# A change to a kernel

A Trainium2 kernel in Tile. Each change is traced through the code before it is run; then its result is given, and at the end why.

## The inputs

From the reference program:

~~~python
D_MODEL = 1024
BATCH = 1
SEQ = 2048
DEPTH = 1
GRID_W = 64
CTX_LEN = 256
N_MIXERS = 4
N_MOD = 6
EPS = 1e-6
FFN_HIDDEN = -(-8 * D_MODEL // (3 * 256)) * 256
GLA_HEADS = 4
GLA_QK = D_MODEL // 2
GLA_VD = D_MODEL
GLA_DK = GLA_QK // GLA_HEADS
GLA_DV = GLA_VD // GLA_HEADS
GLA_RANK = 16
GLA_GATE_NORM = 16.0
GLA_CHUNK = 64
GLA_IN = 2 * GLA_QK + GLA_VD + D_MODEL + 2 * GLA_RANK
HY_SHORT = 3
HY_BANDS = 16
HY_EMB = 1 + 2 * HY_BANDS
HY_FILTER_DIM = 64
HY_DECAY_TARGET = 1e-2
HY_FAST_DECAY = 0.3
HY_SLOW_DECAY = 1.5
ML_HEADS = 4
ML_INNER = 2 * D_MODEL
ML_DH = ML_INNER // ML_HEADS
ML_BLOCK = 4
ML_NBLOCKS = ML_INNER // ML_BLOCK
ML_CONV = 3
ML_CHUNK = 64
S5_GROUP = 16
S5_GROUPS = D_MODEL // S5_GROUP
S5_STATE = 64
S5_DT_MIN = 1e-3
S5_DT_MAX = 1e-1
N_GLA = (DEPTH + 3) // N_MIXERS
N_HY = (DEPTH + 2) // N_MIXERS
N_ML = (DEPTH + 1) // N_MIXERS
N_S5 = DEPTH // N_MIXERS
kernel_name = 'hybrid_gla_hyena_mlstm_s5_trunk'
~~~

The reference program's inputs, by name, type and shape:

~~~text
x: float32 [1, 2048, 1024]
c: float32 [1, 1024]
ctx: float32 [1, 256, 1024]
c_ctx: float32 [1024]
mod_w: float32 [1, 1024, 6144]
mod_b: float32 [1, 6144]
norm_g: float32 [1, 4, 1024]
ffn_w_in: float32 [1, 1024, 5632]
ffn_w_out: float32 [1, 2816, 1024]
gla_w_in: float32 [1, 1024, 3104]
gla_w_gate: float32 [1, 2, 16, 512]
gla_b_gate: float32 [1, 2, 512]
gla_norm_g: float32 [1, 256]
gla_w_out: float32 [1, 1024, 1024]
hy_w_in: float32 [0, 1024, 3072]
hy_conv_w: float32 [0, 3, 3072]
hy_conv_b: float32 [0, 3072]
hy_f_w1: float32 [0, 33, 64]
hy_f_b1: float32 [0, 64]
hy_f_w2: float32 [0, 64, 64]
hy_f_b2: float32 [0, 64]
hy_f_w3: float32 [0, 64, 2048]
hy_f_freq: float32 [0, 64]
hy_f_bias: float32 [0, 1024]
hy_w_out: float32 [0, 1024, 1024]
ml_w_in: float32 [0, 1024, 4096]
ml_conv_w: float32 [0, 3, 2048]
ml_conv_b: float32 [0, 2048]
ml_w_q: float32 [0, 512, 4, 4]
ml_w_k: float32 [0, 512, 4, 4]
ml_w_v: float32 [0, 512, 4, 4]
ml_w_gates: float32 [0, 2, 6144, 8]
ml_b_gates: float32 [0, 2, 8]
ml_norm_g: float32 [0, 2048]
ml_skip: float32 [0, 2048]
ml_w_out: float32 [0, 2048, 1024]
s5_lam_re: float32 [0, 2, 64, 64]
s5_lam_im: float32 [0, 2, 64, 64]
s5_log_dt: float32 [0, 2, 64]
s5_b_re: float32 [0, 64, 64, 16]
s5_b_im: float32 [0, 64, 64, 16]
s5_c_re: float32 [0, 64, 16, 64]
s5_c_im: float32 [0, 64, 16, 64]
s5_d: float32 [0, 1024]
s5_w_glu: float32 [0, 1024, 2048]
~~~

## The kernel

This version passes the check below. Parts that the changes do not touch are left out, as marked.

~~~python
from contextlib import ExitStack
import concourse.bass as bass
from concourse import mybir
from concourse.masks import make_identity
from concourse._compat import with_exitstack
F32 = mybir.dt.float32
F32R = mybir.dt.float32r
I32 = mybir.dt.int32
AF = mybir.ActivationFunctionType
ALU = mybir.AluOpType
PSUM = bass.MemoryType.PSUM
DRAM = bass.MemoryType.DRAM
D = 1024
S = 2048
SC = 256
F = 2816
H = 4
DK = 128
DV = 256
EPS = 1e-6
KT = D // 128
GT = 512
NG = S // GT
NC_ = S // 128
FT = F // 128
F_PARTS = ((0, 8), (8, 15), (15, 22))
@with_exitstack
def trunk(ctx, tc, x, cx, modw, cols, rows, consts, wqkr, wv, wglr, wgate, wout, w1, w2, out):
    nc = tc.nc
    sync = nc.sync
    st = nc.sync
    cst = ctx.enter_context(tc.tile_pool(name="cst", bufs=1))
    dram = ctx.enter_context(tc.tile_pool(name="dram", bufs=1, space=DRAM))
    q_d = [dram.tile([H, 128, GT], F32, name=f"q_d{g}") for g in range(NG)]
    k_d = [dram.tile([H, 128, GT], F32, name=f"k_d{g}") for g in range(NG + 1)]
    v_d = [dram.tile([4, 128, D], F32, name=f"v_d{g}") for g in range(NG + 1)]
    r_d = [dram.tile([KT, 128, GT], F32, name=f"r_d{g}") for g in range(NG)]
    h2_d = [dram.tile([KT, 128, GT], F32, name=f"h2_d{g}") for g in range(NG)]
    l1_d = [dram.tile([128, D], F32, name=f"l1_d{c}") for c in range(NC_)]
    op_d = [dram.tile([128, D], F32, name=f"op_d{c}") for c in range(NC_)]
    ub_d = [dram.tile([128, D], F32, name=f"ub_d{c}") for c in range(NC_)]
    qb_d = [dram.tile([128, H, 128], F32, name=f"qb_d{c}") for c in range(NC_)]
    ident = cst.tile([128, 128], F32, name="ident")
    make_identity(nc, ident)
    col = cst.tile([128, 100], F32, name="col")
    sync.dma_start(out=col, in_=cols)
    ones = cst.tile([128, 128], F32, name="ones")
    nc.gpsimd.memset(ones, 1.0)
    nhalf = cst.tile([128, 4], F32, name="nhalf")
    nc.gpsimd.memset(nhalf, -0.5)
    mcol = cst.tile([128, 3, 3, KT], F32, name="mcol")
    A_d = [dram.tile([1, D], F32, name=f"A_d{j}") for j in range(2)]
    lnDb = cst.tile([128, NC_ + 2, H, 2], F32, name="lnDb")
    fb = cst.tile([128, NC_, H], F32, name="fb")
    Tb = cst.tile([128, H, DV], F32, name="Tb")
    def split(src, hi, lo, e_hi="act"):
        if e_hi == "act":
            nc.scalar.copy(out=hi, in_=src)
        else:
            nc.vector.tensor_copy(out=hi, in_=src)
        nc.vector.tensor_sub(out=lo, in0=src, in1=hi.bitcast(F32))
    def rstd_of(pool, ss, n, width, tag):
        m = pool.tile([128, n], F32, name="m" + tag, tag="m" + tag, bufs=3)
        nc.gpsimd.tensor_scalar(out=m, in0=ss, scalar1=1.0 / width, scalar2=EPS, op0=ALU.mult, op1=ALU.add)
        rs = pool.tile([128, n], F32, name="r" + tag, tag="r" + tag, bufs=3)
        nc.gpsimd.tensor_tensor(out=rs, in0=m, in1=nhalf[:, 0:n], op=ALU.pow)
        return rs
    def mm3(ps, ahi, alo, bhi, blo, start, stop):
        nc.tensor.matmul(out=ps, lhsT=ahi, rhs=bhi, start=start, stop=False)
        nc.tensor.matmul(out=ps, lhsT=ahi, rhs=blo, start=False, stop=False)
        nc.tensor.matmul(out=ps, lhsT=alo, rhs=bhi, start=False, stop=stop)
    def norm_tile(pool, src, rtag):
        junk = pool.tile([128, D], F32, name="xh", tag="xh", bufs=4)
        ss = pool.tile([128, 1], F32, name="ss", tag="ss", bufs=3)
        nc.scalar.activation(out=junk, in_=src, func=AF.Square, accum_out=ss)
        rs = rstd_of(pool, ss, 1, float(D), rtag)
        nc.vector.tensor_scalar_mul(out=junk, in0=src, scalar1=rs[:, 0:1])
        return junk
    def transp_mod(psp, ptag, nb, xhs, k, dst, sc, sh):
        n = len(xhs)
        tp = psp.tile([128, 512], F32, name="tp", tag=ptag, bufs=nb)
        for t in range(n):
            nc.tensor.transpose(out=tp[:, 128 * t:128 * t + 128], in_=xhs[t][:, 128 * k:128 * k + 128], identity=ident)
        nc.scalar.activation(out=dst, in_=tp[:, 0:128 * n], func=AF.Identity, scale=sc, bias=sh)
    p1 = ExitStack()
    p1t = ExitStack()
    hk = p1t.enter_context(tc.tile_pool(name="hk", bufs=2, side="right"))
    wp = p1t.enter_context(tc.tile_pool(name="wp", bufs=2, side="right"))
    c1 = p1.enter_context(tc.tile_pool(name="c1", bufs=1))
    hp = p1.enter_context(tc.tile_pool(name="hp", bufs=2))
    def norm_rows(src, nt):
        xhs = []
        for t in range(nt):
            xt = hp.tile([128, D], F32, name="xt", tag="xt", bufs=2)
            sync.dma_start(out=xt, in_=src[128 * t:128 * t + 128, :])
            xhs.append(norm_tile(hp, xt, "a"))
        return xhs
    silu = cst.tile([128, 2, KT], F32, name="silu")
# ... lines 99 to 105 left out
    with tc.tile_pool(name="pro", bufs=1) as pro, tc.tile_pool(name="prop", bufs=1, space=PSUM) as prop:
        pm = [prop.tile([128, 512], F32, name=f"pm{n}") for n in range(3)]
        macc = [pro.tile([128, 512], F32, name=f"macc{a}") for a in range(2)]
        for k in range(KT):
            mw = pro.tile([128, 2048], F32, name="mw", tag="mw", bufs=4)
# ... lines 111 to 121 left out
            if k == 4:
                xh_ctx = norm_rows(cx, SC // 128)
        mrow = pro.tile([2, 1536], F32, name="mrow")
        for n in range(3):
            nc.scalar.copy(out=mrow[:, 512 * n:512 * n + 512], in_=pm[n][0:2, :])
        pmc = prop.tile([128, 16, 2], F32, name="pmc")
        pmd = prop.tile([128, 2, 4, 2], F32, name="pmd")
        for n in range(12):
            nc.tensor.transpose(out=pmc[:, n, :], in_=mrow[:, 128 * n:128 * n + 128], identity=ident[0:2, 0:2])
        for a in range(2):
            for n in range(4):
                nc.tensor.matmul(out=pmd[:, a, n, :], lhsT=macc[a][:, 128 * n:128 * n + 128], rhs=ones[:, 0:2], start=True, stop=True)
        for a in range(2):
            nc.vector.tensor_add(out=mcol[:, a, 0, :], in0=pmc[:, 0:8, a], in1=col[:, 16:24])
# ... lines 136 to 139 left out
    gp = p1.enter_context(tc.tile_pool(name="gp", bufs=1, reuse_waits="tile"))
    ps1 = p1t.enter_context(tc.tile_pool(name="ps1", bufs=1, space=PSUM, reuse_waits="tile"))
    psg = p1.enter_context(tc.tile_pool(name="psg", bufs=1, space=PSUM, reuse_waits="tile", side="right"))
    mask = [c1.tile([128, 128], I32, name=f"mask{z}") for z in range(2)]
    Mz = [c1.tile([128, 130], F32R, name=f"Mz{z}") for z in range(2)]
    Tf = gp.tile([128, H, DV], F32, name="Tf")
    wgl_hi = c1.tile([128, KT, 128], F32R, name="wgl_hi")
    wgl_lo = c1.tile([128, KT, 128], F32R, name="wgl_lo")
    glrS = [c1.tile([128, GT], F32R, name=f"glrS{i}") for i in range(2)]
    wg = [c1.tile([128, 512], F32R, name=f"wg{z}") for z in range(2)]
    def load_consts():
        ctf = hp.tile([128, D], F32, name="ctf", tag="xt", bufs=2)
        sync.dma_start(out=ctf[:, 0:516], in_=consts)
        for z in range(2):
            nc.vector.tensor_copy(out=mask[z], in_=ctf[:, 128 * z:128 * z + 128])
            nc.vector.tensor_copy(out=Mz[z], in_=ctf[:, 256 + 130 * z:256 + 130 * z + 130])
        lo = wgl_lo.rearrange("p k m -> p (k m)")
        t0 = hp.tile([128, D], F32, name="t0", tag="xt", bufs=2)
        sync.dma_start(out=t0, in_=wglr)
        split(t0, wgl_hi.rearrange("p k m -> p (k m)"), lo)
        for i in range(2):
            nc.vector.tensor_copy(out=glrS[i].rearrange("p (a b) -> p a b", b=128),
                                  in_=ones.unsqueeze(1).to_broadcast([128, 4, 128]))
        for z in range(2):
            t1 = hp.tile([128, D], F32, name="t1", tag="xt", bufs=2)
            sync.dma_start(out=t1[:, 0:512], in_=wgate[z])
            nc.vector.tensor_copy(out=wg[z], in_=t1[:, 0:512])
            nc.vector.tensor_sub(out=t1[:, 0:512], in0=t1[:, 0:512], in1=wg[z].bitcast(F32))
            nc.vector.tensor_scalar_mul(out=t1[:, 0:512], in0=t1[:, 0:512], scalar1=col[:, 99:100])
            nc.vector.scalar_tensor_tensor(out=wg[z], in0=wg[z].bitcast(F32), scalar=col[:, 98:99], in1=t1[:, 0:512],
                                           op0=ALU.mult, op1=ALU.add)
    def make_h(xhs, nt, a):
        hi = [hk.tile([128, GT], F32R, name="hhi", tag="hhi", bufs=10) for k in range(KT)]
        lo = [hk.tile([128, GT], F32R, name="hlo", tag="hlo", bufs=10) for k in range(KT)]
        n = 128 * nt
        for k in range(KT):
            hf = hp.tile([128, GT], F32, name="hf", tag="hf", bufs=2)
            transp_mod(ps1, "tp", 2, xhs, k, hf[:, 0:n], mcol[:, a, 1, k:k + 1], mcol[:, a, 0, k:k + 1])
            split(hf[:, 0:n], hi[k][:, 0:n], lo[k][:, 0:n], "dve")
        return hi, lo
    def load_w(src, tag, wpool, width=1024):
        nb = 5 if tag else 3
        w = wpool.tile([128, width], F32, name="wf" + tag, tag="wf" + tag, bufs=2)
        sync.dma_start(out=w, in_=src)
        hi = wpool.tile([128, width], F32R, name="whi" + tag, tag="whi" + tag, bufs=nb)
        lo = wpool.tile([128, width], F32R, name="wlo" + tag, tag="wlo" + tag, bufs=nb)
        split(w, hi, lo)
        return hi, lo
    ev = [0]
    def evac(dst, src):
        ev[0] += 1
        if ev[0] % 2:
            nc.scalar.copy(out=dst, in_=src)
        else:
            nc.vector.tensor_copy(out=dst, in_=src)
    def col_proj(src, h, n, dst):
        whi, wlo = load_w(src, "", wp)
        ps = ps1.tile([128, 512], F32, name="pj", tag="pj", bufs=2)
        for k in range(KT):
            mm3(ps[:, 0:n], whi[:, 128 * k:128 * k + 128], wlo[:, 128 * k:128 * k + 128], h[0][k][:, 0:n], h[1][k][:, 0:n],
                k == 0, k == KT - 1)
        sb = hk.tile([128, GT], F32, name="stg", tag="stg", bufs=2)
        evac(sb[:, 0:n], ps[:, 0:n])
        st.dma_start(out=dst, in_=sb[:, 0:n])
    def proj_v(h, g, dq, tp, cache):
        if dq not in cache or g == NG - 1:
            cache[dq] = [load_w(wv[dq, kh], "", wp) for kh in range(2)]
        pieces = cache[dq]
        ps = ps1.tile([128, 2, 256], F32, name="pj", tag="pj", bufs=2)
        for t2 in range(2):
            t = 2 * tp + t2
            for k in range(KT):
                whi, wlo = pieces[k // 4]
                ks = slice(256 * (k % 4), 256 * (k % 4) + 256)
                mm3(ps[:, t2, :], h[0][k][:, 128 * t:128 * t + 128], h[1][k][:, 128 * t:128 * t + 128],
                    whi[:, ks], wlo[:, ks], k == 0, k == KT - 1)
        sb = hk.tile([128, 2, 256], F32, name="stg", tag="stg", bufs=2)
        evac(sb, ps)
        for t2 in range(2):
            st.dma_start(out=v_d[g][2 * tp + t2, :, 256 * dq:256 * dq + 256], in_=sb[:, t2, :])
    def proj_glr(h, n, i):
        ps = ps1.tile([128, 512], F32, name="pj", tag="pj", bufs=2)
        for k in range(KT):
            mm3(ps[:, 0:n], wgl_hi[:, k, :], wgl_lo[:, k, :], h[0][k][:, 0:n], h[1][k][:, 0:n], k == 0, k == KT - 1)
        nc.vector.tensor_copy(out=glrS[i][0:96, 0:n], in_=ps[0:96, 0:n])
        nc.vector.tensor_sub(out=glrS[i][32:64, 0:n], in0=ps[32:64, 0:n], in1=glrS[i][32:64, 0:n].bitcast(F32))
    prev = {"lnDf": None}
    def gla_stages(g, i, c, first):
        is_ctx = g == NG
        gc = (NC_ + c) if is_ctx else 4 * g + c
        e = {}
        def gtile(shape, name):
            return psg.tile(shape, F32, name=name, tag="ga", bufs=4)
        def s0():
            e["kc"] = gp.tile([128, H, 128], F32, name="kc", tag="kc", bufs=1)
            sync.dma_start(out=e["kc"], in_=k_d[g][:, :, 128 * c:128 * c + 128].rearrange("h p t -> p h t"))
            if not is_ctx:
                e["qc"] = gp.tile([128, H, 128], F32, name="qc", tag="qc", bufs=1)
                sync.dma_start(out=e["qc"], in_=q_d[g][:, :, 128 * c:128 * c + 128].rearrange("h p t -> p h t"))
            e["vc"] = gp.tile([128, D], F32, name="vc", tag="vc", bufs=1)
            sync.dma_start(out=e["vc"], in_=v_d[g][c])
            e["g"] = []
            for z in range(2):
                pre = gtile([128, 512], "pre")
                nc.tensor.matmul(out=pre, lhsT=glrS[i][:, 128 * c:128 * c + 128], rhs=wg[z], start=True, stop=True)
                ab = gp.tile([128, 512], F32, name="ab", tag="ab", bufs=2)
                nc.scalar.activation(out=ab, in_=pre, func=AF.Abs)
                nc.scalar.activation(out=ab, in_=ab, func=AF.Exp, scale=-1.0)
                nc.scalar.activation(out=ab, in_=ab, func=AF.Ln, bias=1.0)
                nc.vector.scalar_tensor_tensor(out=ab, in0=pre, scalar=0.0, in1=ab, op0=ALU.min, op1=ALU.subtract)
                ghi = gp.tile([128, 512], F32R, name="ghi", tag="ghi", bufs=2)
                glo = gp.tile([128, 512], F32R, name="glo", tag="glo", bufs=2)
                split(ab, ghi, glo, "dve")
                e["g"].append((ghi, glo))
        def s1():
            e["ks"], e["qs"] = [], []
            for z in range(2):
                ghi, glo = e["g"][z]
                eq = gp.tile([128, H, 128], F32, name="eq", tag="eq", bufs=2) if not is_ctx else None
                ek = gp.tile([128, H, 128], F32, name="ek", tag="ek", bufs=2)
                lnD = gp.tile([128, H, 2], F32, name="lnDf", tag="lnDf", bufs=2) if z == 0 else lnDb[:, gc]
                last = 127 if z == 0 else 0
                for hh in range(2):
                    B = gtile([128, 2, 130], "B")
                    for h2 in range(2):
                        h = 2 * hh + h2
                        nc.tensor.matmul(out=B[:, h2, :], lhsT=ghi[:, 128 * h:128 * h + 128], rhs=Mz[z], start=True, stop=False)
                        nc.tensor.matmul(out=B[:, h2, :], lhsT=glo[:, 128 * h:128 * h + 128], rhs=Mz[z], start=False, stop=True)
                    hs = slice(2 * hh, 2 * hh + 2)
                    nc.scalar.activation(out=ek[:, hs, :], in_=B[:, :, 0:128], func=AF.Exp, scale=-1.0)
                    if not is_ctx:
                        nc.scalar.activation(out=eq[:, hs, :], in_=B[:, :, 0:128], func=AF.Exp)
                    nc.vector.tensor_copy(out=lnD[:, hs, 0:1], in_=B[:, :, 128:129])
                    nc.vector.tensor_copy(out=lnD[:, hs, 1:2], in_=B[:, :, last:last + 1])
                nc.vector.tensor_mul(out=ek, in0=e["kc"], in1=ek)
                e["ks"].append(ek)
                if not is_ctx:
                    nc.vector.scalar_tensor_tensor(out=eq, in0=e["qc"], scalar=DK ** -0.5, in1=eq, op0=ALU.mult, op1=ALU.mult)
                    e["qs"].append(eq)
                    if z == 1:
                        st.dma_start(out=qb_d[gc], in_=eq)
                if z == 0:
                    if prev["lnDf"] is not None:
                        fz = gp.tile([128, H], F32, name="fz", tag="fz", bufs=2)
                        nc.vector.tensor_add(out=fz, in0=prev["lnDf"][:, :, 1], in1=lnD[:, :, 0])
                        nc.scalar.activation(out=fz, in_=fz, func=AF.Exp)
                        e["fz"] = fz
                    prev["lnDf"] = lnD
            e["vhi"] = gp.tile([128, D], F32R, name="vhi", tag="vhi", bufs=1)
            e["vlo"] = gp.tile([128, D], F32R, name="vlo", tag="vlo", bufs=1)
            split(e["vc"], e["vhi"], e["vlo"])
        def s2():
            e["pm"] = []
            if not is_ctx:
                for z in range(2):
# ... lines 295 to 297 left out
                    p = gp.tile([128, H, 128], F32, name=f"p{z}", tag="ab", bufs=2)
# ... lines 299 to 302 left out
            for z in range(2):
# ... lines 304 to 306 left out
                khi = gp.tile([128, H, 128], F32R, name="khi", tag="khi", bufs=2)
                klo = gp.tile([128, H, 128], F32R, name="klo", tag="klo", bufs=2)
                split(kt, khi, klo)
                e["kt"].append((khi, klo))
            if not is_ctx:
                nc.vector.tensor_add(out=e["pm"][0], in0=e["pm"][0], in1=e["pm"][1])
                e["phi"] = gp.tile([128, H, 128], F32R, name="phi", tag="phi", bufs=1)
                e["plo"] = gp.tile([128, H, 128], F32R, name="plo", tag="plo", bufs=1)
                split(e["pm"][0], e["phi"], e["plo"], "dve")
                e["qhi"] = gp.tile([128, H, 128], F32R, name="qhi", tag="qhi", bufs=1)
                e["qlo"] = gp.tile([128, H, 128], F32R, name="qlo", tag="qlo", bufs=1)
                split(e["qs"][0], e["qhi"], e["qlo"], "dve")
                e["shi"] = gp.tile([128, H, DV], F32R, name="shi", tag="shi", bufs=1)
                e["slo"] = gp.tile([128, H, DV], F32R, name="slo", tag="slo", bufs=1)
# ... lines 321 to 325 left out
        def s3():
            vhi, vlo = e["vhi"], e["vlo"]
            for z in range(2):
                khi, klo = e["kt"][z]
                if z == 1 and not (is_ctx and c == 0):
                    ub = gp.tile([128, H, DV], F32, name="ub", tag="ub", bufs=1)
                for hh in range(2):
                    U = gtile([128, 2, DV], "U")
# ... lines 334 to 350 left out
                if z == 1:
                    if is_ctx and c == 1:
                        fx = gp.tile([128, H], F32, name="fx", tag="fx", bufs=1)
                        nc.vector.tensor_add(out=fx, in0=lnDb[:, NC_ + 1, :, 1], in1=lnDb[:, NC_, :, 0])
                        nc.scalar.activation(out=fx, in_=fx, func=AF.Exp)
                        for h in range(H):
                            nc.vector.scalar_tensor_tensor(out=Tb[:, h, :], in0=ub[:, h, :], scalar=fx[:, h:h + 1],
                                                           in1=Tb[:, h, :], op0=ALU.mult, op1=ALU.add)
                    elif not is_ctx:
                        st.dma_start(out=ub_d[gc], in_=ub.rearrange("p h v -> p (h v)"))
            if is_ctx:
                return
            osb = gp.tile([128, H, DV], F32, name="osb", tag="osb", bufs=1)
            for hh in range(2):
                o = gtile([128, 2, DV], "o")
                for h2 in range(2):
                    h = 2 * hh + h2
                    vs = slice(DV * h, DV * h + DV)
                    mm3(o[:, h2, :], e["phi"][:, h, :], e["plo"][:, h, :], vhi[:, vs], vlo[:, vs], True, False)
                    mm3(o[:, h2, :], e["qhi"][:, h, :], e["qlo"][:, h, :], e["shi"][:, h, :], e["slo"][:, h, :], False, True)
                nc.scalar.copy(out=osb[:, 2 * hh:2 * hh + 2, :], in_=o)
            st.dma_start(out=op_d[gc], in_=osb.rearrange("p h v -> p (h v)"))
        return [s0, s1, s2, s3]
    def proj_units(g, h, n):
        u = []
        glr = lambda: proj_glr(h, n, 1 if g == NG else g % 2)
        if g != NG:
            u.append(glr)
        cache = {}
        for hd in range(H):
            u.append(lambda hd=hd: col_proj(wqkr[4 + hd], h, n, k_d[g][hd][:, 0:n]))
        uq = [lambda hd=hd: col_proj(wqkr[hd], h, n, q_d[g][hd]) for hd in range(H)]
        if g == NG - 1:
            u += uq
            for tp in range(2):
                for dq in range(4):
                    u.append(lambda dq=dq, tp=tp: proj_v(h, g, dq, tp, cache))
        else:
            for dq in range(4):
                for tp in range(n // 256):
                    u.append(lambda dq=dq, tp=tp: proj_v(h, g, dq, tp, cache))
            if g != NG:
                u += uq
        if g != NG:
            for j in range(KT):
                u.append(lambda j=j: col_proj(wqkr[8 + j], h, GT, r_d[g][j]))
        else:
            u.append(glr)
        return u
    def mod_units():
        mp = hp
        us = []
        st8 = {}
        def accum(sg, k0):
            if k0 == 0:
                st8[sg] = mp.tile([128, D], F32, name="acc", tag="acc", bufs=1)
            acc = st8[sg]
            for k in range(k0, k0 + 1):
                mw = mp.tile([128, D], F32, name="xt", tag="xt", bufs=2)
                sync.dma_start(out=mw, in_=modw[128 * k:128 * k + 128, D * sg:D * sg + D])
                if k == 0:
                    nc.vector.tensor_scalar_mul(out=acc, in0=mw, scalar1=silu[:, 0, 0:1])
                else:
                    nc.vector.scalar_tensor_tensor(out=acc, in0=mw, scalar=silu[:, 0, k:k + 1], in1=acc,
                                                   op0=ALU.mult, op1=ALU.add)
        def finish(sg):
            acc = st8[sg]
            if sg in (2, 5):
                j = 0 if sg == 2 else 1
                b1 = mp.tile([128, D], F32, name="xt", tag="xt", bufs=2)
                sync.dma_start(out=b1, in_=rows[2 * j:2 * j + 1, :].to_broadcast([128, D]))
                for n in range(2):
                    ps = ps1.tile([128, 512], F32, name="pj", tag="pj", bufs=2)
                    nc.tensor.matmul(out=ps, lhsT=ones, rhs=acc[:, 512 * n:512 * n + 512], start=True, stop=True)
                    nc.vector.tensor_add(out=b1[:, 512 * n:512 * n + 512], in0=ps, in1=b1[:, 512 * n:512 * n + 512])
                b2 = mp.tile([128, D], F32, name="xt", tag="xt", bufs=2)
                sync.dma_start(out=b2, in_=rows[2 * j + 1:2 * j + 2, :].to_broadcast([128, D]))
                nc.vector.tensor_mul(out=b1, in0=b1, in1=b2)
                st.dma_start(out=A_d[j], in_=b1[0:1, :])
            else:
                ps = ps1.tile([128, KT, 2], F32, name="pj", tag="pj", bufs=2)
                for k in range(KT):
                    nc.tensor.matmul(out=ps[:, k, :], lhsT=acc[:, 128 * k:128 * k + 128], rhs=ones[:, 0:2], start=True, stop=True)
                nc.vector.tensor_add(out=mcol[:, 2, sg - 3, :], in0=ps[:, :, 0], in1=col[:, 16 + 8 * sg:24 + 8 * sg])
                if sg == 4:
                    nc.vector.scalar_tensor_tensor(out=mcol[:, 2, 1, :], in0=mcol[:, 2, 1, :], scalar=1.0,
                                                   in1=col[:, 80:88], op0=ALU.add, op1=ALU.mult)
        for sg in (2, 3, 4, 5):
            for k0 in range(KT):
                us.append(lambda sg=sg, k0=k0: accum(sg, k0))
            us.append(lambda sg=sg: finish(sg))
        return us
    h = make_h(xh_ctx, SC // 128, 1)
    pu = proj_units(NG, h, SC)
    for i, u in enumerate(pu):
        if i == 6:
            hn = [make_h(norm_rows(x[0:GT, :], 4), 4, 0)]
        if i == 6:
            load_consts()
        u()
    stages = []
    for c in range(2):
        stages += gla_stages(NG, 1, c, c == 0)
    gaps = (2, 1, 2, 1)
    LAST_AT = 13
    mu = []
    for g in range(NG):
        h = hn[0]
        pu = proj_units(g, h, GT)
        nq = 17
        extra = {}
        xh_n = []
        if g + 1 < NG:
            for t in range(4):
                extra[18 + t] = lambda t=t: xh_n.extend(norm_rows(x[GT * (g + 1) + 128 * t:GT * (g + 1) + 128 * t + 128, :], 1))
        if g == 1:
            mu = mod_units()
        wait = 0
        last = g == NG - 1
        if last:
            tail = pu[-3:]
            pu = pu[:-3]
        for i, u in enumerate(pu):
            u()
            if not last and i + 1 == nq:
                for c in range(4):
                    stages += gla_stages(g, g % 2, c, False)
            if i in extra:
                extra[i]()
            if mu and i >= 1:
                mu.pop(0)()
            if last:
                if i + 1 >= LAST_AT:
                    while stages:
                        stages.pop(0)()
                    for f in slots.get(i + 1 - LAST_AT, ()):
                        f()
                elif stages:
                    stages.pop(0)()
            else:
                wait -= 1
                if stages and wait <= 0:
                    ph = (len(stages) - 1) % 4
                    stages.pop(0)()
                    wait = gaps[3 - ph]
            if g == NG - 2 and i + 1 == len(pu):
                slots = {}
# ... lines 498 to 510 left out
    sp = p2.enter_context(tc.tile_pool(name="sp", bufs=2, reuse_waits="tile"))
    c2 = p2.enter_context(tc.tile_pool(name="c2", bufs=1, reuse_waits="tile"))
    ps2 = p2t.enter_context(tc.tile_pool(name="ps2", bufs=1, space=PSUM, reuse_waits="tile", side="right"))
    wo = {}
    def load_wo(ks, pool, spool):
        for k in ks:
            wo[k] = [pool.tile([128, D], F32R, name=f"wo_{n}{k}") for n in ("hi", "lo")]
        for k in ks:
            w = spool.tile([128, D], F32, name="wof", tag="xt2", bufs=2)
            sync.dma_start(out=w, in_=wout[128 * k:128 * k + 128, :])
            split(w, *wo[k])
    def back(gc):
        e = {}
        def rload(zs=(0, 1)):
            if "rt" not in e:
                e["rt"] = sp.tile([128, KT, 128], F32, name="rt", tag="rt", bufs=3)
            rt = e["rt"]
            src = r_d[gc // 4][:, :, 128 * (gc % 4):128 * (gc % 4) + 128].rearrange("k p t -> p k t")
            ks = slice(4 * zs[0], 4 * zs[-1] + 4)
            sync.dma_start(out=rt[:, ks, :], in_=src[:, ks, :])
            if len(zs) == 1:
                with tc.issue_after(last_exp):
                    nc.scalar.activation(out=rt[:, ks, :], in_=rt[:, ks, :], func=AF.Silu)
        def b0():
            ub = sp.tile([128, H, DV], F32, name="ub2", tag="ub2", bufs=2)
            sync.dma_start(out=ub.rearrange("p h v -> p (h v)"), in_=ub_d[gc])
            qb = sp.tile([128, H, 128], F32, name="qb2", tag="qb2", bufs=2)
            sync.dma_start(out=qb, in_=qb_d[gc])
            op = sp.tile([128, H, DV], F32, name="op2", tag="op2", bufs=4)
# ... lines 540 to 543 left out
            shi = sp.tile([128, H, DV], F32R, name="shi2", tag="shi2", bufs=2)
            slo = sp.tile([128, H, DV], F32R, name="slo2", tag="slo2", bufs=2)
# ... lines 546 to 550 left out
            qhi = sp.tile([128, H, 128], F32R, name="qhi2", tag="qhi2", bufs=2)
            qlo = sp.tile([128, H, 128], F32R, name="qlo2", tag="qlo2", bufs=2)
            split(qb, qhi, qlo)
            e["q"], e["s"] = (qhi, qlo), (shi, slo)
        def b1():
            (qhi, qlo), (shi, slo), op = e["q"], e["s"], e["op"]
            ss = sp.tile([128, H], F32, name="ssh", tag="ssh", bufs=3)
            on = sp.tile([128, H, DV], F32, name="on", tag="on", bufs=2)
            for hh in range(2):
                o = ps2.tile([128, 2, DV], F32, name="o2", tag="pa", bufs=4)
# ... lines 561 to 574 left out
        def mk_o():
            p = c2 if gc % 2 else c2b
            e["o"] = [p.tile([128, KT, 128], F32R, name=n, tag=n, bufs=1) for n in ("ohi", "olo")]
        def b2(zs=(0, 1)):
# ... lines 579 to 582 left out
            for kh in zs:
                ks = slice(4 * kh, 4 * kh + 4)
                tp = ps2.tile([128, 4, 128], F32, name="tp2", tag="pa", bufs=4)
# ... lines 586 to 593 left out
        def b3(n):
            ohi, olo = e["o"]
            if n == 0:
                e["y"] = sq.tile([128, D], F32, name="y2", tag="y2", bufs=2)
                e["ss2"] = sq.tile([128, 2], F32, name="ss2", tag="ss2", bufs=2)
                e["py"] = []
            ns = slice(512 * n, 512 * n + 512)
            py = ps2y.tile([128, 512], F32, name="py", tag="py", bufs=4)
            for k in range(KT):
                mm3(py, ohi[:, k, :], olo[:, k, :], wo[k][0][:, ns], wo[k][1][:, ns], k == 0, k == KT - 1)
            nc.scalar.activation(out=e["y"][:, ns], in_=py, func=AF.Square, accum_out=e["ss2"][:, n:n + 1])
            e["py"].append(py)
        def b4(xhs):
            y, ss2, pys = e["y"], e["ss2"], e["py"]
            xt = sq.tile([128, D], F32, name="xt2", tag="xt2", bufs=2)
            sync.dma_start(out=xt, in_=x[128 * gc:128 * gc + 128, :])
            sst = sq.tile([128, 1], F32, name="sst", tag="sst", bufs=2)
# ... lines 611 to 620 left out
    def h2_units(g, xhs):
        def one(k):
            hf = sq.tile([128, GT], F32, name="hf2", tag="hf2", bufs=2)
            transp_mod(ps2, "pa", 4, xhs, k, hf, mcol[:, 2, 1, k:k + 1], mcol[:, 2, 0, k:k + 1])
            st.dma_start(out=h2_d[g][k], in_=hf)
        return [lambda k=k: one(k) for k in range(KT)]
# ... lines 627 to 646 left out
    sq = p2t.enter_context(tc.tile_pool(name="sq", bufs=2, reuse_waits="tile", side="right"))
    c2b = p2.enter_context(tc.tile_pool(name="c2b", bufs=1, reuse_waits="tile", side="right"))
    ps2y = p2.enter_context(tc.tile_pool(name="ps2y", bufs=1, space=PSUM, reuse_waits="tile"))
    load_wo(range(4, KT), c2b, sq)
    A2 = sq.tile([128, D], F32, name="A2", tag="A2", bufs=1)
# ... lines 652 to 672 left out
    w3 = p3.enter_context(tc.tile_pool(name="w3", bufs=2, reuse_waits="tile"))
    h3a = p3.enter_context(tc.tile_pool(name="h3a", bufs=1, reuse_waits="tile"))
    a3 = p3.enter_context(tc.tile_pool(name="a3", bufs=1, reuse_waits="tile"))
    w4 = p3.enter_context(tc.tile_pool(name="w4", bufs=2, reuse_waits="tile"))
    r3 = {}
    def open_rest():
        for u in pend:
            u()
        p2t.close()
        r3["h"] = p3.enter_context(tc.tile_pool(name="h3b", bufs=1, reuse_waits="tile", side="right"))
        r3["y"] = p3.enter_context(tc.tile_pool(name="y3p", bufs=1, reuse_waits="tile", side="right"))
        r3["ps"] = p3.enter_context(tc.tile_pool(name="ps3o", bufs=1, space=PSUM, reuse_waits="tile", side="right"))
        r3["A5"] = r3["y"].tile([128, D], F32, name="A5", tag="A5", bufs=1)
        sync.dma_start(out=r3["A5"], in_=A_d[1].to_broadcast([128, D]))
    ps3 = p3.enter_context(tc.tile_pool(name="ps3", bufs=1, space=PSUM, reuse_waits="tile"))
    def load_h2(g):
        hl = (h3a if g % 2 else r3["h"]).tile([128, KT, 2, GT], F32R, name="h2hl", tag="h2hl", bufs=1)
        for k in range(KT):
            hf = (w3.tile([128, GT], F32, name="h2f", tag="sg", bufs=2) if g == NG - 1 and k % 2 else
                  w3.tile([128, GT], F32, name="h2f", tag="h2f", bufs=2))
            sync.dma_start(out=hf, in_=h2_d[g][k])
            split(hf, hl[:, k, 0, :], hl[:, k, 1, :], "act" if g == NG - 1 and k % 2 else "dve")
        return hl[:, :, 0, :], hl[:, :, 1, :]
    def ffn_group(g, h2):
        y, ss, nxt = [], {}, None
        for pi, (f0, f1) in enumerate(F_PARTS):
            acts = []
            for f in range(f0, f1):
                pg = ps3.tile([128, 512], F32, name="pg", tag="pgu", bufs=4)
                pu = ps3.tile([128, 512], F32, name="pu", tag="pgu", bufs=4)
# ... lines 703 to 707 left out
                alo = a3.tile([128, GT], F32R, name="alo", tag="alo", bufs=9)
                sg = w3.tile([128, GT], F32, name="sg", tag="sg", bufs=2)
                nc.scalar.activation(out=sg, in_=pg, func=AF.Silu)
                nc.vector.tensor_mul(out=sg, in0=sg, in1=pu)
                ahi = a3.tile([128, GT], F32R, name="ahi", tag="ahi", bufs=9)
# ... lines 713 to 718 left out
                if f == 2:
# ... lines 720 to 723 left out
                    y += [r3["y"].tile([128, D], F32, name="y3", tag="y3", bufs=4) for t in range(4)]
            last = pi == len(F_PARTS) - 1
            fs = list(range(f0, f1))
            for n in range(2):
                ns = slice(512 * n, 512 * n + 512)
                po = [r3["ps"].tile([128, 512], F32, name="po", tag="po", bufs=4) for t in range(4)]
                def mm_out(f, t, w):
                    ts = slice(128 * t, 128 * t + 128)
                    a = acts[f - f0]
                    mm3(po[t], a[0][:, ts], a[1][:, ts], w[0], w[1], f == f0, f == f1 - 1)
# ... lines 734 to 739 left out
                for t in range(4):
# ... lines 741 to 746 left out
                    if last:
                        if n == 0:
                            ss[t] = a3.tile([128, 3], F32, name="ss3", tag="ss3", bufs=5)
                        junk = w3.tile([128, GT], F32, name="junk", tag="sg", bufs=2)
                        nc.scalar.activation(out=junk, in_=y[t][:, ns], func=AF.Square, accum_out=ss[t][:, n:n + 1])
                        nc.vector.tensor_mul(out=y[t][:, ns], in0=y[t][:, ns], in1=r3["A5"][:, ns])
                        if n == 1:
                            gc = 4 * g + t
                            l1 = r3["y"].tile([128, D], F32, name="l13", tag="l13", bufs=2)
                            sync.dma_start(out=l1, in_=l1_d[gc])
                            nc.gpsimd.tensor_tensor(out=ss[t][:, 2:3], in0=ss[t][:, 0:1], in1=ss[t][:, 1:2], op=ALU.add)
                            rs = rstd_of(a3, ss[t][:, 2:3], 1, float(D), "z")
                            ot = r3["y"].tile([128, D], F32, name="ot", tag="ot", bufs=2)
                            nc.vector.scalar_tensor_tensor(out=ot, in0=y[t], scalar=rs[:, 0:1], in1=l1,
                                                           op0=ALU.mult, op1=ALU.add)
                            st.dma_start(out=out[128 * gc:128 * gc + 128, :], in_=ot)
        return nxt
    with tc.high_priority():
        h2 = load_h2(NG - 1)
    for g in range(NG - 1, -1, -1):
        h2 = ffn_group(g, h2)
    p3.close()
_ORDER = ["x", "cx", "modw", "cols", "rows", "consts", "wqkr", "wv", "wglr", "wgate", "wout", "w1", "w2"]
def _layout(i):
    import numpy as np
    f = np.float32
    a = {}
    a["x"] = np.ascontiguousarray(i["x"][0])
    a["cx"] = np.ascontiguousarray(i["ctx"][0])
    a["modw"] = np.ascontiguousarray(i["mod_w"][0])
    mb = i["mod_b"][0]
    ng = i["norm_g"][0]
    sel = np.zeros((2, 128), f)
    sel[0, 0:64] = 1.0
    sel[0, 96] = 1.0
    sel[1] = 1.0 - sel[0]
    a["cols"] = np.ascontiguousarray(np.concatenate(
        [i["c"][0].reshape(8, 128), i["c_ctx"].reshape(8, 128), mb.reshape(48, 128), ng.reshape(32, 128),
         i["gla_norm_g"][0].reshape(2, 128), sel], axis=0).T)
    a["rows"] = np.ascontiguousarray(np.stack([mb[2 * D:3 * D], ng[1], mb[5 * D:6 * D], ng[3]]))
    t = np.arange(128)
    tp = t[:, None]
    cs = np.zeros((128, 516), f)
    cs[:, 0:128] = -(tp <= t[None]).astype(f)
    cs[:, 128:256] = -(tp >= t[None]).astype(f)
    cs[:, 256:384] = ((tp <= t[None]).astype(f) - (tp <= 63).astype(f)) / 16
    cs[:, 384:386] = (tp <= 63).astype(f) / 16
    cs[:, 386:514] = ((tp >= t[None]).astype(f) - (tp >= 64).astype(f)) / 16
    cs[:, 514:516] = (tp >= 64).astype(f) / 16
    a["consts"] = cs
    w = i["gla_w_in"][0]
    def colp(m):
        n = m.shape[1] // 128
        return m.reshape(8, 128, n, 128).transpose(2, 1, 0, 3).reshape(n, 128, 1024)
    a["wqkr"] = np.ascontiguousarray(np.concatenate([colp(w[:, 0:1024]), colp(w[:, 2048:3072])], axis=0))
    a["wv"] = np.ascontiguousarray(
        w[:, 1024:2048].reshape(2, 4, 128, 4, 256).transpose(3, 0, 2, 1, 4).reshape(4, 2, 128, 1024))
    gl = w[:, 3072:3104].reshape(8, 128, 1, 32)
    a["wglr"] = np.ascontiguousarray(np.broadcast_to(gl, (8, 128, 4, 32)).transpose(1, 0, 2, 3).reshape(128, 1024))
    wg = np.zeros((2, 128, 512), f)
    for z in range(2):
        for r in range(3):
            wg[z, 32 * r + 16 * z:32 * r + 16 * z + 16] = i["gla_w_gate"][0, z]
        wg[z, 96] = i["gla_b_gate"][0, z]
        wg[z, 97] = i["gla_b_gate"][0, z]
    a["wgate"] = wg
    a["wout"] = np.ascontiguousarray(i["gla_w_out"][0])
    w1 = i["ffn_w_in"][0]
    a["w1"] = np.ascontiguousarray(np.stack([colp(w1[:, 0:F]), colp(w1[:, F:])], axis=1).reshape(2 * FT, 128, 1024))
    a["w2"] = np.ascontiguousarray(i["ffn_w_out"][0].reshape(FT, 128, 2, 512).transpose(2, 0, 1, 3))
    return a
def kernel(**inputs):
    import numpy as np
    import concourse.bacc as bacc
    import concourse.tile as tile
    from concourse.bass_utils import run_bass_kernel_spmd
    inputs = {n: np.asarray(v) for n, v in inputs.items()}
    arrays = _layout(inputs)
    nc = bacc.Bacc("TRN2", target_bir_lowering=False, num_devices=1)
    args = [nc.dram_tensor(n, arrays[n].shape, mybir.dt.from_np(arrays[n].dtype), kind="ExternalInput").ap()
            for n in _ORDER]
    args.append(nc.dram_tensor("out_0_dram", (S, D), F32, kind="ExternalOutput").ap())
    with tile.TileContext(nc) as tc:
# ... lines 830 to 833 left out
~~~

## The check

Each version is built for the chip and then run in the instruction-level simulator with its race detector on. The run must end, and the outputs must be finite and agree with the reference within bounds. A version can fail by a data race, a semaphore race, a deadlock, NaN or inf, wrong values, a read of memory that it has not written, or a refusal by the build. The simulator fills memory that was never written with NaN and refuses most reads of bytes that still belong to an earlier tile. Tile gives a tile its slot at its first write; tiles of one tag take their slots in the order in which the code first writes them, while other ready work may be reordered; a deadlock over slots is found when the kernel is built.

## Change 1, to the kernel above

~~~diff
--- before.py
+++ after.py
@@ -25,7 +25,7 @@
 FT = F // 128
 F_PARTS = ((0, 8), (8, 15), (15, 22))
 @with_exitstack
-def trunk(ctx, tc, x, cx, modw, cols, rows, consts, wqkr, wv, wglr, wgate, wout, w1, w2, out):
+def trunk(ctx, tc, x, cx, modw, cols, rows, consts, wqkr, wv, wvg, wgate, wout, w1, w2, out):
     nc = tc.nc
     sync = nc.sync
     st = nc.sync
@@ -141,10 +141,11 @@
     ps1 = p1t.enter_context(tc.tile_pool(name="ps1", bufs=1, space=PSUM, reuse_waits="tile"))
     psg = p1.enter_context(tc.tile_pool(name="psg", bufs=1, space=PSUM, reuse_waits="tile", side="right"))
     mask = [c1.tile([128, 128], I32, name=f"mask{z}") for z in range(2)]
-    Mz = [c1.tile([128, 130], F32R, name=f"Mz{z}") for z in range(2)]
+    Mz = [c1.tile([128, 130], F32, name=f"Mz{z}") for z in range(2)]
     Tf = gp.tile([128, H, DV], F32, name="Tf")
-    wgl_hi = c1.tile([128, KT, 128], F32R, name="wgl_hi")
-    wgl_lo = c1.tile([128, KT, 128], F32R, name="wgl_lo")
+    glt = [c1.tile([128, 128], F32R, name=f"glt{i}") for i in range(4)]
+    for i in range(4):
+        nc.vector.tensor_copy(out=glt[i][:, 96:128], in_=ones[:, 0:32])
     glrS = [c1.tile([128, GT], F32R, name=f"glrS{i}") for i in range(2)]
     wg = [c1.tile([128, 512], F32R, name=f"wg{z}") for z in range(2)]
     def load_consts():
@@ -153,13 +154,6 @@
         for z in range(2):
             nc.vector.tensor_copy(out=mask[z], in_=ctf[:, 128 * z:128 * z + 128])
             nc.vector.tensor_copy(out=Mz[z], in_=ctf[:, 256 + 130 * z:256 + 130 * z + 130])
-        lo = wgl_lo.rearrange("p k m -> p (k m)")
-        t0 = hp.tile([128, D], F32, name="t0", tag="xt", bufs=2)
-        sync.dma_start(out=t0, in_=wglr)
-        split(t0, wgl_hi.rearrange("p k m -> p (k m)"), lo)
-        for i in range(2):
-            nc.vector.tensor_copy(out=glrS[i].rearrange("p (a b) -> p a b", b=128),
-                                  in_=ones.unsqueeze(1).to_broadcast([128, 4, 128]))
         for z in range(2):
             t1 = hp.tile([128, D], F32, name="t1", tag="xt", bufs=2)
             sync.dma_start(out=t1[:, 0:512], in_=wgate[z])
@@ -177,11 +171,25 @@
             transp_mod(ps1, "tp", 2, xhs, k, hf[:, 0:n], mcol[:, a, 1, k:k + 1], mcol[:, a, 0, k:k + 1])
             split(hf[:, 0:n], hi[k][:, 0:n], lo[k][:, 0:n], "dve")
         return hi, lo
+    def load_vg(src):
+        w = wp.tile([128, 4, 288], F32, name="wfg", tag="wf", bufs=2)
+        sync.dma_start(out=w, in_=src)
+        hi = wp.tile([128, 4, 320], F32R, name="whig", tag="whi", bufs=3)
+        lo = wp.tile([128, 4, 256], F32R, name="wlog", tag="wlo", bufs=3)
+        nc.scalar.copy(out=hi[:, :, 0:288], in_=w)
+        nc.vector.tensor_sub(out=lo, in0=w[:, :, 0:256], in1=hi[:, :, 0:256].bitcast(F32))
+        nc.vector.tensor_sub(out=hi[:, :, 288:320], in0=w[:, :, 256:288], in1=hi[:, :, 256:288].bitcast(F32))
+        return hi, lo
     def load_w(src, tag, wpool, width=1024):
         nb = 5 if tag else 3
-        w = wpool.tile([128, width], F32, name="wf" + tag, tag="wf" + tag, bufs=2)
-        sync.dma_start(out=w, in_=src)
-        hi = wpool.tile([128, width], F32R, name="whi" + tag, tag="whi" + tag, bufs=nb)
+        if wpool is wp:
+            w = wpool.tile([128, 1152], F32, name="wf", tag="wf", bufs=2)[:, 0:width]
+            sync.dma_start(out=w, in_=src)
+            hi = wpool.tile([128, 1280], F32R, name="whi", tag="whi", bufs=3)[:, 0:width]
+        else:
+            w = wpool.tile([128, width], F32, name="wf" + tag, tag="wf" + tag, bufs=2)
+            sync.dma_start(out=w, in_=src)
+            hi = wpool.tile([128, width], F32R, name="whi" + tag, tag="whi" + tag, bufs=nb)
         lo = wpool.tile([128, width], F32R, name="wlo" + tag, tag="wlo" + tag, bufs=nb)
         split(w, hi, lo)
         return hi, lo
@@ -217,12 +225,43 @@
         evac(sb, ps)
         for t2 in range(2):
             st.dma_start(out=v_d[g][2 * tp + t2, :, 256 * dq:256 * dq + 256], in_=sb[:, t2, :])
-    def proj_glr(h, n, i):
-        ps = ps1.tile([128, 512], F32, name="pj", tag="pj", bufs=2)
-        for k in range(KT):
-            mm3(ps[:, 0:n], wgl_hi[:, k, :], wgl_lo[:, k, :], h[0][k][:, 0:n], h[1][k][:, 0:n], k == 0, k == KT - 1)
-        nc.vector.tensor_copy(out=glrS[i][0:96, 0:n], in_=ps[0:96, 0:n])
-        nc.vector.tensor_sub(out=glrS[i][32:64, 0:n], in0=ps[32:64, 0:n], in1=glrS[i][32:64, 0:n].bitcast(F32))
+        if dq == 1:
+            while turns:
+                turns.pop(0)()
+    turns = []
+    def proj_vg(h, g, tp, cache):
+        if 0 not in cache or g == NG - 1:
+            cache[0] = [load_vg(wvg[kh]) for kh in range(2)]
+        pieces = cache[0]
+        i = 1 if g == NG else g % 2
+        sb = hk.tile([128, 2, 256], F32, name="stg", tag="stg", bufs=2)
+        for t2 in range(2):
+            t = 2 * tp + t2
+            ps = ps1.tile([128, 512], F32, name="pj", tag="pj", bufs=2)
+            for k in range(KT):
+                whi, wlo = pieces[k // 4]
+                hhi = h[0][k][:, 128 * t:128 * t + 128]
+                hlo = h[1][k][:, 128 * t:128 * t + 128]
+                ops = [(320, hhi, whi), (256, hhi, wlo), (288, hlo, whi)]
+                if k == KT - 1:
+                    ops = ops[1:] + ops[:1]
+                for j, (n, a, w) in enumerate(ops):
+                    nc.tensor.matmul(out=ps[:, 0:n], lhsT=a, rhs=w[:, k % 4, 0:n], start=(k == 0 and j == 0),
+                                     stop=(k == KT - 1 and j == 2))
+            evac(sb[:, t2, :], ps[:, 0:256])
+            gs = hk.tile([128, 32], F32, name="gs", tag="gs", bufs=2)
+            nc.vector.tensor_copy(out=gs, in_=ps[:, 288:320])
+            nc.vector.tensor_add(out=gs, in0=ps[:, 256:288], in1=gs)
+            nc.vector.tensor_copy(out=glt[2 * (tp % 2) + t2][:, 0:32], in_=gs)
+            nc.vector.tensor_copy(out=glt[2 * (tp % 2) + t2][:, 64:96], in_=gs)
+            nc.vector.tensor_sub(out=glt[2 * (tp % 2) + t2][:, 32:64], in0=gs, in1=glt[2 * (tp % 2) + t2][:, 0:32].bitcast(F32))
+            st.dma_start(out=v_d[g][t, :, 0:256], in_=sb[:, t2, :])
+        def turn():
+            tps = ps1.tile([128, 512], F32, name="tpg", tag="tp", bufs=2)
+            for t2 in range(2):
+                nc.tensor.transpose(out=tps[:, 128 * t2:128 * t2 + 128], in_=glt[2 * (tp % 2) + t2].bitcast(F32), identity=ident)
+            nc.vector.tensor_copy(out=glrS[i][:, 256 * tp:256 * tp + 256], in_=tps[:, 0:256])
+        turns.append(turn)
     prev = {"lnDf": None}
     def gla_stages(g, i, c, first):
         is_ctx = g == NG
@@ -247,14 +286,11 @@
                 nc.scalar.activation(out=ab, in_=ab, func=AF.Exp, scale=-1.0)
                 nc.scalar.activation(out=ab, in_=ab, func=AF.Ln, bias=1.0)
                 nc.vector.scalar_tensor_tensor(out=ab, in0=pre, scalar=0.0, in1=ab, op0=ALU.min, op1=ALU.subtract)
-                ghi = gp.tile([128, 512], F32R, name="ghi", tag="ghi", bufs=2)
-                glo = gp.tile([128, 512], F32R, name="glo", tag="glo", bufs=2)
-                split(ab, ghi, glo, "dve")
-                e["g"].append((ghi, glo))
+                e["g"].append(ab)
         def s1():
             e["ks"], e["qs"] = [], []
             for z in range(2):
-                ghi, glo = e["g"][z]
+                gz = e["g"][z]
                 eq = gp.tile([128, H, 128], F32, name="eq", tag="eq", bufs=2) if not is_ctx else None
                 ek = gp.tile([128, H, 128], F32, name="ek", tag="ek", bufs=2)
                 lnD = gp.tile([128, H, 2], F32, name="lnDf", tag="lnDf", bufs=2) if z == 0 else lnDb[:, gc]
@@ -263,8 +299,7 @@
                     B = gtile([128, 2, 130], "B")
                     for h2 in range(2):
                         h = 2 * hh + h2
-                        nc.tensor.matmul(out=B[:, h2, :], lhsT=ghi[:, 128 * h:128 * h + 128], rhs=Mz[z], start=True, stop=False)
-                        nc.tensor.matmul(out=B[:, h2, :], lhsT=glo[:, 128 * h:128 * h + 128], rhs=Mz[z], start=False, stop=True)
+                        nc.tensor.matmul(out=B[:, h2, :], lhsT=gz[:, 128 * h:128 * h + 128], rhs=Mz[z], start=True, stop=True)
                     hs = slice(2 * hh, 2 * hh + 2)
                     nc.scalar.activation(out=ek[:, hs, :], in_=B[:, :, 0:128], func=AF.Exp, scale=-1.0)
                     if not is_ctx:
@@ -373,9 +408,6 @@
         return [s0, s1, s2, s3]
     def proj_units(g, h, n):
         u = []
-        glr = lambda: proj_glr(h, n, 1 if g == NG else g % 2)
-        if g != NG:
-            u.append(glr)
         cache = {}
         for hd in range(H):
             u.append(lambda hd=hd: col_proj(wqkr[4 + hd], h, n, k_d[g][hd][:, 0:n]))
@@ -384,18 +416,16 @@
             u += uq
             for tp in range(2):
                 for dq in range(4):
-                    u.append(lambda dq=dq, tp=tp: proj_v(h, g, dq, tp, cache))
+                    u.append(lambda dq=dq, tp=tp: proj_v(h, g, dq, tp, cache) if dq else proj_vg(h, g, tp, cache))
         else:
             for dq in range(4):
                 for tp in range(n // 256):
-                    u.append(lambda dq=dq, tp=tp: proj_v(h, g, dq, tp, cache))
+                    u.append(lambda dq=dq, tp=tp: proj_v(h, g, dq, tp, cache) if dq else proj_vg(h, g, tp, cache))
             if g != NG:
                 u += uq
         if g != NG:
             for j in range(KT):
                 u.append(lambda j=j: col_proj(wqkr[8 + j], h, GT, r_d[g][j]))
-        else:
-            u.append(glr)
         return u
     def mod_units():
         mp = hp
@@ -451,18 +481,18 @@
     stages = []
     for c in range(2):
         stages += gla_stages(NG, 1, c, c == 0)
-    gaps = (2, 1, 2, 1)
-    LAST_AT = 13
+    gaps = (2, 2, 1, 1)
+    LAST_AT = 12
     mu = []
     for g in range(NG):
         h = hn[0]
         pu = proj_units(g, h, GT)
-        nq = 17
+        nq = 16
         extra = {}
         xh_n = []
         if g + 1 < NG:
             for t in range(4):
-                extra[18 + t] = lambda t=t: xh_n.extend(norm_rows(x[GT * (g + 1) + 128 * t:GT * (g + 1) + 128 * t + 128, :], 1))
+                extra[17 + t] = lambda t=t: xh_n.extend(norm_rows(x[GT * (g + 1) + 128 * t:GT * (g + 1) + 128 * t + 128, :], 1))
         if g == 1:
             mu = mod_units()
         wait = 0
@@ -766,7 +796,7 @@
     for g in range(NG - 1, -1, -1):
         h2 = ffn_group(g, h2)
     p3.close()
-_ORDER = ["x", "cx", "modw", "cols", "rows", "consts", "wqkr", "wv", "wglr", "wgate", "wout", "w1", "w2"]
+_ORDER = ["x", "cx", "modw", "cols", "rows", "consts", "wqkr", "wv", "wvg", "wgate", "wout", "w1", "w2"]
 def _layout(i):
     import numpy as np
     f = np.float32
@@ -801,8 +831,8 @@
     a["wqkr"] = np.ascontiguousarray(np.concatenate([colp(w[:, 0:1024]), colp(w[:, 2048:3072])], axis=0))
     a["wv"] = np.ascontiguousarray(
         w[:, 1024:2048].reshape(2, 4, 128, 4, 256).transpose(3, 0, 2, 1, 4).reshape(4, 2, 128, 1024))
-    gl = w[:, 3072:3104].reshape(8, 128, 1, 32)
-    a["wglr"] = np.ascontiguousarray(np.broadcast_to(gl, (8, 128, 4, 32)).transpose(1, 0, 2, 3).reshape(128, 1024))
+    gl = w[:, 3072:3104].reshape(2, 4, 128, 32).transpose(0, 2, 1, 3)
+    a["wvg"] = np.ascontiguousarray(np.concatenate([a["wv"][0].reshape(2, 128, 4, 256), gl], axis=3))
     wg = np.zeros((2, 128, 512), f)
     for z in range(2):
         for r in range(3):
~~~

### Trace

1. Hunks in order.
- Signature, `_ORDER`, `_layout`: `wglr` becomes `wvg`, shape [2,128,4,288] (256 v columns of dq 0 plus 32 gate columns).
- `Mz` becomes F32. `wgl_hi/lo` go. Four `glt` tiles [128,128] F32R are added, with columns 96:128 set to ones.
- `load_consts` loses the `wglr` load and the ones fill of `glrS`.
- `load_vg` is new, on tags wf, whi, wlo. `load_w` on `wp` widens wf to 1152 and whi to 1280.
- `proj_glr` goes. `proj_vg` (tags pj, stg, gs) and a deferred `turn` (tag tp) write `glrS`; `proj_v` with `dq == 1` runs the turns.
- s0 keeps `ab` in `e["g"]`; ghi and glo go. s1 uses one fp32 matmul per head.
- `proj_units` loses `glr`. `gaps`, `LAST_AT`, `nq` and `extra` shift.

2. Do the values match? Row index of `w` is 512·kh + 128·j + p in both `wv[0]` and `gl`, and `w[:, k % 4, ...]` of `pieces[k // 4]` matches k. Columns 0:256 get hhi·whi + hhi·wlo + hlo·whi. Columns 256:288 get hhi·ghi + hlo·ghi and 288:320 get hhi·glo. `gs` is their sum, the same three terms as `mm3`.

3. Written-bits in `ps`. The first matmul (k=0, j=0) has n=320 and `start=True`, so it covers every column later touched. At k=7 the order is 256, 288, 320, and `stop` lands on the 320-wide one. 320 fp32 fits one bank. Each t2 has its own pj tile, so no two groups share a bank.

4. Operands. `tensor_add(out=gs, in0=ps[:, 256:288], in1=gs)` has one PSUM input, the limit in the Trainium skill, "PSUM — Partial Sum Buffer". `evac` on ScalarE and the VectorE reads touch one tile, which Tile serialises by bank. The transpose takes `glt.bitcast(F32)` into an F32 PSUM tile. The s1 matmul has F32 on both sides, N=130.

5. `glrS` coverage. A turn writes all 128 partitions of columns 256·tp to 256·tp+255: rows 0:32 hi, 32:64 lo, 64:96 hi, 96:128 ones, as before. Context: n=256, tp=0, units are 4 k, vg, v1 (turn), v2, v3; chunks 0 and 1 read columns 0:256, all written. `load_consts` at i==6 still runs, since there are 8 units. `glt` index `2*(tp%2)+t2` keeps tp 0 and tp 1 apart, so the two turns deferred to dq=1 read their own tiles.

6. Do stages read `glrS[i]` before it is overwritten? Groups 0 to 2 now have 4+8+4+8 = 24 units. `ph = (len-1)%4`, so s0, s1, s2, s3 take gaps 2, 2, 1, 1, six units per chunk.
- g=0: context stages pop at i=0,2,4,5 and 6,8,10,11. Group 0 stages join at i=15: c0 at 15,17,19,20; c1 s0 at 21, s1 at 23; 10 remain.
- g=1: c1 s2 at 0, s3 at 1; c2 at 2,4,6,7; c3 at 8,10,12,13. They read `glrS[0]`, while the turn at i=6 writes `glrS[1]`, whose context readers are long emitted.
- g=2 repeats this with parity swapped.
- g=3: units k 0-3, q 4-7, vg tp0 8, v1 9 (turn), 10, 11, vg tp1 12, v1 13 (turn). The 10 leftover stages pop at i=0..9. `slots` key 0 fires at i=11, key 2 at i=13. Every key moves by one with the units, and old key 0 also followed the four tp0 v units.
The contents of `slots` (lines 498 to 510) are left out. If chunks 2 and 3 start only after their v data (i=15, key 4), the turn at key 2 precedes them.

7. Slots of whi and wlo, bufs=3. For g<3, vg holds 2 pieces over tp0 and tp1, then dq=1 needs 2 more: one free slot, one released when the vg matmuls end. Those matmuls do not wait on the turns. For g=3 each unit reloads. No cycle arises here.

8. Tag "ab", bufs=2: its lifetime changed. Before, both `ab` tiles died inside s0 after `split`. Now they live until the s1 matmuls read `gz`. s2 allocates `p` with `tag="ab", bufs=2`. First-write order on the tag: ab0, ab1 (s0), p0, p1 (s2), then the next chunk's ab0, ab1. p0 needs ab0 released, which happens after the z=0 matmuls of s1; those wait on "ga" slots, freed by the activations and `lnD` copies, and none of these needs p. The next ab0 needs p1 released, by the `tensor_add` in s2, and the next ab1 needs p0 released: `split(e["pm"][0], phi, plo)` in s2, waiting on phi (bufs=1) from the previous s3, already emitted. With chunks strictly in sequence, as in the `stages` list, the chain closes.

9. Does the last group interleave chunks? The dictionary `slots` suggests a schedule by key. If s0 of chunk c+1 is emitted between s1 and s2 of chunk c, the order is ab(c+1) ×2, then p(c) ×2. The p tiles then need ab(c+1) released by s1(c+1) matmuls. Those for z=0 need only "ga" slots, whose first writes follow code order. If s1(c+1) is emitted after s2(c), its B tiles come behind s2(c)'s PSUM tiles on the 4-slot tag, and the score tiles among those are freed only by writes into p: 2 score tiles plus 2 kt tiles fill the tag, kt drains through `split` and frees slots, and s3(c) U tiles could also sit ahead. s3's `o` needs phi, hence p. That order could deadlock, but it rests on the unseen lines, and kc, qc, vc (bufs=1) limit how early s0(c+1) can land. The printed lines show no such order.

10. Space. SBUF per partition: wf +1024 bytes (2×512), whi +3072 (3×1024), `glt` +2048, gs about +256; removed are `wgl_hi/lo` 8192 and ghi/glo 8192. The net is about −10 KiB. PSUM: `tpg` reuses tag tp and vg reuses pj, so no bank is added.

11. Turn and `make_h` share tag tp, bufs=2. In the context group the turn at i=5 precedes `make_h` at i=6; it waits on `glt` writes from VectorE and is freed by its own copy. The `glrS` write waits on earlier s0 matmuls, all emitted before it by step 6.

12. DRAM. `v_d[g][t, :, 0:256]` is written for each t; dq 1 to 3 fill the rest by i=11, before `nq`=16 releases the stages. q finishes at i=15, the same unit after which stages join. `extra` keys 17 to 20 lie within 24 units.

13. Weighing. No fault is certain from the printed lines. The possible ones are a build-time deadlock on tag "ab" in the last group's unseen schedule, then a builder refusal of a new operand form. The riskiest new access is the s0 read of `glrS[i]` without the ones fill; it is closed by `nc.vector.tensor_copy(out=glrS[i][:, 256 * tp:256 * tp + 256], in_=tps[:, 0:256])` running at dq=1. The forecast is a pass.

Verdict before the run: it passes the check (chance of passing: 66 in 100).

### Result

The version passed the check.

## Why change 1 passed

A near version produced NaN or inf:

~~~text
NonfiniteError: tpg_621 has 8192 nan elements, 25%
~~~

From that version to this one (the hunks that bear on the fault; 5 others are left out):

~~~diff
--- before.py
+++ after.py
@@ -142,7 +142,9 @@
     psg = p1.enter_context(tc.tile_pool(name="psg", bufs=1, space=PSUM, reuse_waits="tile", side="right"))
     mask = [c1.tile([128, 128], I32, name=f"mask{z}") for z in range(2)]
-    Mz = [c1.tile([128, 130], F32R, name=f"Mz{z}") for z in range(2)]
+    Mz = [c1.tile([128, 130], F32, name=f"Mz{z}") for z in range(2)]
     Tf = gp.tile([128, H, DV], F32, name="Tf")
-    glt = [c1.tile([128, 128], F32R, name=f"glt{i}") for i in range(2)]
+    glt = [c1.tile([128, 128], F32R, name=f"glt{i}") for i in range(4)]
+    for i in range(4):
+        nc.vector.tensor_copy(out=glt[i][:, 96:128], in_=ones[:, 0:32])
     glrS = [c1.tile([128, GT], F32R, name=f"glrS{i}") for i in range(2)]
     wg = [c1.tile([128, 512], F32R, name=f"wg{z}") for z in range(2)]
@@ -153,6 +155,4 @@
             nc.vector.tensor_copy(out=mask[z], in_=ctf[:, 128 * z:128 * z + 128])
             nc.vector.tensor_copy(out=Mz[z], in_=ctf[:, 256 + 130 * z:256 + 130 * z + 130])
-        for i in range(2):
-            nc.vector.tensor_copy(out=glt[i][:, 96:128], in_=ones[:, 0:32])
         for z in range(2):
             t1 = hp.tile([128, D], F32, name="t1", tag="xt", bufs=2)
~~~

The weakest place is the first read of `glt[...][:, 96:128]`. `proj_vg` writes only columns 0:96, the transpose reads all 128, and the ones fill of `glrS` is gone.

The deciding rule comes from the code and the check: every byte that a transpose carries on to a later read needs an earlier writer, and unwritten memory is NaN. The context units run k at i=0 to 3, `proj_vg` at 4, `proj_v` with `dq == 1` at 5, and `load_consts()` only at `i == 6`.

The near version filled the ones inside `load_consts` at i=6, after the first transpose of `glt` (the hunk that places that transpose is not printed). Each of two tiles then had 32 unwritten columns: 2×32×128 = 8192 of the 128×256 = 32768 elements written in `tpg`, 25%, which matches the message on `tpg_621`.

This version keeps it right with `nc.vector.tensor_copy(out=glt[i][:, 96:128], in_=ones[:, 0:32])` directly after the allocation. Deferring the turn alone would not help, because i=5 still precedes i=6 (not run). On a chip the near version would likely feed stale bytes into rows 96:128 of `glrS`, of which rows 96 and 97 multiply the bias rows of `wg` (not run). The simulator pass settles nothing about the chip.

The trace in hindsight. The forecast was right. Step 5 decided it, with step 1's note that columns 96:128 are set to ones. It never placed that fill before the turn at i=5, and step 13 named the `glrS` copy as the closing line, not the fill.

Step 8 holds. Its wait on "the previous s3, already emitted" is only absent in group 0 chunk 0, where `phi` first appears and has no previous holder.

The end of step 6 and all of step 9 rested on the left-out `slots` lines. The pass settles that deadlock doubt on tag "ab", the new operand forms and the space.

To carry over. When a constant fill moves to a new tile or a consumer moves earlier in a list of units, number the units and check that the fill is emitted before the first instruction that reads the whole tile, a transpose included.
